# A change to a kernel

A Trainium2 kernel in raw Bass. Each change is traced through the code before it is run; then its result is given, and at the end why.

## The inputs

From the reference program:

~~~python
D_MODEL = 1024
BATCH = 1
SEQ = 256
DEPTH = 2
DEC_BATCH = 8
DEC_SEQ = 4
PAST_LEN = 256
PAGE_SIZE = 128
HEAD_DIM = 64
H_A = 8
H_B = 8
KV_B = 2
G_B = H_B // KV_B
H_IDX = 8
D_IDX = 64
MOBA_BLOCK = 256
MOBA_TOPK = 3
DSA_TOPK = 256
NUM_BUCKETS = 32
MAX_DISTANCE = 128
D_CONV = D_MODEL
CONV_W = 3
N_GROUPS = 4
EXPERTS_PER_GROUP = 8
N_EXPERTS = N_GROUPS * EXPERTS_PER_GROUP
EXPERT_TOPK = 2
D_EXPERT = D_MODEL // 2
EXPERT_ROWS = 128
MOBA_Q_CHUNK = 32
DSA_Q_CHUNK = 128
LN_EPS = 1e-5
N_ATTN_LAYERS = (DEPTH + 1) // 2
N_CONV_LAYERS = DEPTH // 2
ATTN_COLS = (H_A * HEAD_DIM, H_A * HEAD_DIM, H_A * HEAD_DIM,
             H_B * HEAD_DIM, KV_B * HEAD_DIM, KV_B * HEAD_DIM,
             H_IDX * D_IDX, D_IDX, H_IDX)
ATTN_SPLITS = tuple(int(s) for s in np.cumsum(ATTN_COLS)[:-1])
ATTN_IN = sum(ATTN_COLS)
ATTN_OUT = (H_A + H_B) * HEAD_DIM
kernel_name = 'hybrid_moba_dsa_shortconv_hmoe_step'
F32 = jnp.float32
~~~

The reference program's inputs, by name, type and shape:

~~~text
x_prompt: float32 [1, 256, 1024]
x_sample: float32 [8, 4, 1024]
cache_k_a: float32 [1, 20, 128, 8, 64]
cache_v_a: float32 [1, 20, 128, 8, 64]
cache_k_b: float32 [1, 20, 128, 2, 64]
cache_v_b: float32 [1, 20, 128, 2, 64]
cache_k_idx: float32 [1, 20, 128, 64]
state_conv: float32 [1, 8, 2, 1024]
page_table: int32 [8, 2]
rel_bias: float32 [32, 16]
w_attn_in: float32 [1, 1024, 2888]
w_attn_out: float32 [1, 1024, 1024]
w_conv_in: float32 [1, 1024, 3072]
conv_w: float32 [1, 3, 1024]
w_conv_out: float32 [1, 1024, 1024]
w_router_group: float32 [2, 1024, 4]
b_router_group: float32 [2, 4]
w_router_expert: float32 [2, 1024, 32]
b_router_expert: float32 [2, 32]
w_exp_gate: float32 [2, 32, 1024, 512]
w_exp_up: float32 [2, 32, 1024, 512]
w_exp_down: float32 [2, 32, 512, 1024]
ln_g: float32 [2, 2, 1024]
ln_b: float32 [2, 2, 1024]
~~~

## The kernel

This version passes the check below. Parts that the changes do not touch are left out, as marked.

~~~python
import math
from contextlib import ExitStack
import numpy as np
import concourse.bass as bass
from concourse import mybir
F32 = mybir.dt.float32
I32 = mybir.dt.int32
U32 = mybir.dt.uint32
ALU = mybir.AluOpType
ACT = mybir.ActivationFunctionType
AX = mybir.AxisListType
D = 1024
DC = D // 128
SEQ = 256
DEC_B, DEC_T = 8, 4
NS = DEC_B * DEC_T
NTOK = SEQ + NS
TILES = [(0, 128), (128, 128), (256, NS)]
STEPS = (0, 2, 1)
DEPTH = 2
ALPHA = (2 * DEPTH) ** 0.25
EPS = 1e-5
PAST, PAGE = 256, 128
N_PAGES = PAST // PAGE
NK_S = PAST + DEC_T
HD, HA, HB, KVB, HI = 64, 8, 8, 2, 8
HEADS = HA + HB
TOPK_P = 64
TOPK_S = 65
ROUNDS_P = TOPK_P // 8
ROUNDS_S = -(-TOPK_S // 8)
PADS_S = ROUNDS_S * 8 - TOPK_S
IDX_SCALE = 1.0 / math.sqrt(64 * HI)
QK_SCALE = 1.0 / math.sqrt(HD)
NEG, TAKEN = -1e30, -3e38
NE, NG, EPG, FE = 32, 4, 8, 512
FC = FE // 128
CAP = 64
PASSES = -(-NTOK // CAP)
SLOTS = PASSES * NE * CAP
DIST0 = PAST + DEC_T - 1
TABLE_W = 388
W_BLOCKS = [(2304, 512), (2816, 72), (0, 512), (512, 512), (1024, 512), (1536, 512), (2048, 256)]
QA, KA, QB, KB, QI, KI, KBS = 0, 4, 8, 12, 13, 17, 18
PROJ = ([(0, 128 * c, 128, QI + c, None, None) for c in range(4)]
# ... lines 46 to 51 left out
P_KI, P_IDX, P_VA, P_KB, P_END = 5, 8, 18, 24, 27
P_MOBA = 19
PROJ_END = [sum(1 for p in PROJ if p[0] <= k) for k in range(len(W_BLOCKS))]
C_ID, C_TRI, C_ONE, C_IOTA, C_STAY = 0, 128, 256, 384, 512
C_REP, C_PAT, C_HM, C_NEW, C_OH = 512, 768, 832, 840, 904
C_END = C_OH + TABLE_W
# ... lines 58 to 83 left out
def build(nc, t):
    with ExitStack() as ctx:
        build_in(nc, t, ctx)
def build_in(nc, t, ctx):
    def sem(name):
        return ctx.enter_context(nc.semaphore(name))
    TOTAL = 53200
    mem = ctx.enter_context(nc.sbuf_tensor("mem", [128, TOTAL], F32))
    def region(lo, hi):
        at = [lo]
        def take(*dims):
            n = int(np.prod(dims))
            a = mem[:, at[0]:at[0] + n]
            at[0] += n + n % 2
            assert at[0] <= hi, (lo, hi, at[0])
            names = "abcd"[:len(dims)]
            if len(dims) > 1:
                sizes = {x: d for x, d in zip(names[:-1], dims)}
                a = a.rearrange("p (" + " ".join(names) + ") -> p " + " ".join(names), **sizes)
            return a
        return take
    SLOT = 3 * DC * FE
    S0 = TOTAL - 3 * SLOT
    WORK = 9536
    common = region(0, WORK)
    CST = common(C_STAY)
    X = common(3, D)
    XT = common(DC, NTOK)
    LNP = common(2, D)
    WR = common(DEPTH, DC, NG + NE)
    RBI = common(DEPTH, NG + NE)
    SLOTI, SLOTQ, TOKI, IDXC, FLAG = common(6), common(6), common(2, 3, 2), common(2), common(2)
    TOKF, IDXG, IDXY, HITS = common(3, 2), common(NE // 2), common(NE // 2), common(NE // 2)
    ZERO = common(2 * SLOTS // 128)
    NEGH, L8, GT, GATE, EF, RK, QQ, SLOTF = common(1), common(8), common(6), common(6), common(6), common(6), common(6), common(6)
    TOP8, GIX, EIX, GSUM, RR, DEN = common(8), common(8), common(8), common(3), common(3), common(3)
    HOT, HOTK, LG, PEN, RANKT = common(3, NE), common(6, NE), common(NG + NE), common(NG), common(2, NE)
    STATS, MV, VE, RSTD = common(12), common(3, 2), common(3), common(3)
    XT_BANKS, LG_BANKS, RK_BANKS = (5, 6), (0, 4, 2), (7, 1, 3)
    ID, TRI, ONE = CST[:, C_ID:C_ID + 128], CST[:, C_TRI:C_TRI + 128], CST[:, C_ONE:C_ONE + 128]
    IOTA, IOTA_PAIR = CST[:, C_IOTA:C_IOTA + NE], CST[:, C_IOTA:C_IOTA + 2 * CAP]
    slots = [mem[:, S0 + k * SLOT:S0 + (k + 1) * SLOT] for k in range(3)]
    WG = [s[:, 0:4096].rearrange("p (c f) -> p c f", c=DC) for s in slots]
    WU = [s[:, 4096:8192].rearrange("p (c f) -> p c f", c=DC) for s in slots]
    WD = [s[:, 8192:12288].rearrange("p (c n) -> p c n", c=FC) for s in slots]
    slot0 = region(S0, S0 + SLOT)
    WOUT, V, KTOK = slot0(DC, D), slot0(3, 648), slot0(3, 704)
    att = region(S0 + SLOT, TOTAL)
    WIN = [att(DC, 512) for _ in range(3)]
    att_rest = region(S0 + 2 * SLOT, TOTAL)
    QKVT, BM = att_rest(19, NTOK), att_rest(17, 256)
    PB, COMB = att_rest(5, 256), att_rest(4, 256)
    YT = XT
    sample = region(S0 + SLOT, S0 + SLOT + 3 * 4096)
    KRAW = [sample(N_PAGES, 704) for _ in range(2)]
    KTB = [sample(6, NK_S) for _ in range(2)]
    over_bm = region(S0 + 2 * SLOT + 19 * NTOK, TOTAL)
    KRAW.append(over_bm(N_PAGES, 704))
    VRAW = [sample(N_PAGES, 640) for _ in range(2)] + [over_bm(N_PAGES, 640) for _ in range(4)] + [a[:, :, 0:640] for a in KRAW[0:2]]
    OM = region(S0 + SLOT + 2 * N_PAGES * 704, S0 + 2 * SLOT)(2, 2, 512)
    QAS, QBS, QIS, PT = sample(4, DEC_B, 32), sample(DEC_B, 32), sample(DEC_B, 32), sample(4, 3, 128)
    RIS = [sample(NK_S) for _ in range(2)]
    work = region(WORK, S0)
    PTB, SELM, ACC, RELU = work(2, 2, 128), work(2, 256), work(2, 256), work(4, 256)
    YA = RELU
    SBIAS, SMASK, PS4, SCS = work(2, NK_S), work(NK_S), work(4, NK_S), work(NK_S + PADS_S)
    AC = work(C_END - C_STAY)
    TAB, RB = work(TABLE_W), work(17)
    MX, SUM, RIN = work(32), work(32), work(32)
    SMX, SSUM, SRIN, MX8, WVT, WV, WM, PGT, PN = work(4), work(4), work(4), work(8), work(8), work(2), work(2, 32), work(16), work(4, 32)
    REP, PAT, HM, NEW, OH = (AC[:, a - C_STAY:b - C_STAY] for a, b in (
        (C_REP, C_PAT), (C_PAT, C_HM), (C_HM, C_NEW), (C_NEW, C_OH), (C_OH, C_END)))
    NYP = 2
    moe = region(WORK, S0)
    HID, HT, YP, OHP = moe(2, FE), moe(2, FC, CAP), moe(NYP, D), moe(2, 3, 2 * CAP)
    XROW = moe(2, D)
    XG = XROW[:, 0, :]
    XT2 = XT.rearrange("p c n -> p (c n)")
    XGT = [a.rearrange("p (c n) -> p c n", c=DC) for a in (XT2[:, 0:DC * 2 * CAP], XT2[:, DC * 2 * CAP:2 * DC * 2 * CAP])]
    YG = region(WORK, S0)(6, D)
    WC = [slots[2 * (k // 3)][:, 4096 * (k % 3):4096 * (k % 3 + 1)].rearrange("p (c n) -> p c n", c=DC) for k in range(6)]
    WCO = region(S0 + SLOT, TOTAL)(DC, D)
    ULT = region(S0 + SLOT + 8192, TOTAL)(D)
    cv = region(WORK, S0)
    ZT, UB, HSB, CB = cv(DC, NTOK), cv(2, SEQ + 2 + DEC_B * 6), cv(2, NTOK), cv(2, NTOK)
    behind_yg = region(WORK + 6 * D, S0)
    SCT, UL = behind_yg(DC, 19), behind_yg(DC, 18)
    SCW = X[NS:NS + 19, 2, :]
    bank = [ctx.enter_context(nc.psum_tensor(f"bank{i}", [128, 512], F32)) for i in range(8)]
    SHIFTS = 16
    N_BIAS = 128 // SHIFTS + 9
    table_d = nc.dram_tensor("bias_table", [SHIFTS, 17, TABLE_W], F32).ap()
    ROW0, ROW1, NROWS, NOWHERE = 2 * NTOK + 1, 1, 3 * NTOK + 1, 4 * NTOK + 1
    xrows_d = [nc.dram_tensor(f"x_rows{i}", [NTOK, D], F32).ap() for i in range(DEPTH)]
    slot_tok_d = [nc.dram_tensor(f"slot_token{i}", [SLOTS, 2], I32).ap() for i in range(DEPTH)]
    yrows_d = [nc.dram_tensor(f"y_rows{i}", [NROWS, D], F32).ap() for i in range(DEPTH)]
    def token_rows(table, k, lo, n):
        if k == 0:
            return table[ROW0 + lo:ROW0 + lo + n]
        return table[ROW1:ROW1 + 2 * NTOK].rearrange("(t two) d -> t two d", two=2)[lo:lo + n, 0, :]
# ... lines 184 to 188 left out
    xT_psum, xT_evac, proj_psum, proj_evac = (sem(n) for n in ("xT_psum", "xT_evac", "proj_psum", "proj_evac"))
# ... lines 190 to 195 left out
    kt_psum, kt_evac, k_new, q_zero, q_cut, smp_S, smp_Sevac, smp_relu = (
        sem(n) for n in ("kt_psum", "kt_evac", "k_new", "q_zero", "q_cut", "smp_S", "smp_Sevac", "smp_relu"))
# ... lines 198 to 216 left out
    def linker(eng, own):
        n = [0]
        def link(ins):
            n[0] += 1
            ins.then_inc(own, 1)
            eng.wait_ge(own, n[0])
        return link
    def wait(eng, s, value):
        if isinstance(value, int) and value <= 0:
            return
        eng.wait_ge(s, value)
    def number(i, u):
        return 6 * i + u
    ORDER = [(2, 1, 0), (0, 2, 1)]
    def slot_of(layer, u):
        return ORDER[layer][u % 3]
    def slot_loads(layer, i, u):
        before = sum(1 for e in range(layer * NE) if slot_of(0, e) == slot_of(layer, u))
        return 16 * (before + 2 * i + u // 3 + 1)
    def store_count(layer, q):
        return 16 * (layer * (NPAIR // NYP) + q // NYP + 1)
    NPAIR = NE // 2
    def row_loads(layer, q):
        return 16 * (layer * (NPAIR // 2) + q // 2 + 1)
    AHEAD, NP, NSB = 4, 5, 2
    S_BANKS = (0, 1)
    def t_bank(u):
        return 2 + u % 2 if u < 2 * HA else 2
    def o_bank(u):
        return 4 + (u // 4) % 2 if u < 2 * HA else 3
    KEY_BANK = 7
    def proj_bank(g):
        return 4 + g % 4 if g < P_MOBA else 6 + g % 2
# ... lines 250 to 254 left out
    def load_batch(eng, b, caches, buf, done):
        for pg in range(N_PAGES):
            page = eng.value_load(PGT[0:1, b * N_PAGES + pg:b * N_PAGES + pg + 1].bitcast(I32), min_val=0, max_val=n_phys - 1)
            for cache, lo, n in caches:
                eng.dma_start(buf[:, pg, lo:lo + n], cache[page]).then_inc(done, 16)
# ... lines 260 to 264 left out
    def _(sp):
# ... lines 266 to 269 left out
        for k, (lo, n) in enumerate(W_BLOCKS):
# ... lines 271 to 276 left out
        def load_ln(k):
            sp.dma_start(LNP[:, 0, :], t["ln_g"][k // 2, k % 2].partition_broadcast(128)).then_inc(ld_ln, 16)
            sp.dma_start(LNP[:, 1, :], t["ln_b"][k // 2, k % 2].partition_broadcast(128)).then_inc(ld_ln, 16)
        load_ln(0)
        sp.wait_ge(proj_evac, len(PROJ))
        sp.dma_start(t["new_v_a_prompt"].rearrange(flat).rearrange(tiled, p=128), V[:, 0:2, 0:512]).then_inc(st_rows, 16)
        sp.dma_start(t["new_v_b_prompt"].rearrange(flat).rearrange(tiled, p=128), V[:, 0:2, 512:640]).then_inc(st_rows, 16)
# ... lines 284 to 295 left out
        sp.dma_start(t["new_k_idx_sample"].rearrange("l b t d -> (l b t) d"), KTOK[0:NS, 2, 640:704]).then_inc(st_rows, 16)
        for b in range(2, DEC_B):
            wait(sp, kt_psum, 3 * (b - 2))
            if b == 2:
                sp.wait_ge(att_scored, 2 * HA)
            load_batch(sp, b, k_caches, KRAW[b % 3], ld_k[b % 3])
        for b in range(6, DEC_B):
            sp.wait_ge(kt_psum, 3 * (b + 1))
            load_batch(sp, b, v_caches, VRAW[b], ld_v)
# ... lines 305 to 308 left out
        def load_gate_up(layer, e):
            i, u = e // 6, e % 6
            k = slot_of(layer, u)
            if e >= 3:
                sp.wait_ge(gu_psum, NE * layer + e - 2)
            sp.dma_start(WG[k], t["w_exp_gate"][layer, e].rearrange("(p c) f -> p c f", c=DC)).then_inc(ld_wg[k], 16)
            sp.dma_start(WU[k], t["w_exp_up"][layer, e].rearrange("(p c) f -> p c f", c=DC)).then_inc(ld_wu[k], 16)
        def load_down(layer, e):
            i, u = e // 6, e % 6
            k = slot_of(layer, u)
            if e >= 3:
                sp.wait_ge(dn_psum, NE * layer + e - 2)
            sp.dma_start(WD[k], t["w_exp_down"][layer, e].rearrange("(c p) n -> p c n", p=128)).then_inc(ld_wd[k], 16)
        def load_expert(layer, e):
            load_gate_up(layer, e)
            load_down(layer, e)
# ... lines 325 to 348 left out
        def load_outputs(layer):
            for k in range(NYP):
                sp.wait_ge(st_y[k], store_count(layer, NPAIR - NYP + k))
            for j in range(6):
                i = STEPS[j // 2]
                lo, n = TILES[i]
                sp.dma_start(YG[0:n, j, :], token_rows(yrows_d[layer], j % 2, lo, n)).then_inc(ld_y[j], 16)
# ... lines 356 to 362 left out
        def load_conv(half, parts=range(3)):
            for part in parts:
                lo = part * D + half * 512
                sp.dma_start(WC[3 * half + part], w_cv[:, :, lo:lo + 512]).then_inc(ld_wc[half], 16)
# ... lines 367 to 391 left out
        sp.wait_ge(st_out, 80)
    @block.gpsimd
    def _(pool):
        nc.gpsimd.memset(ZERO.bitcast(I32), NOWHERE).then_inc(zero_set, 1)
        nc.gpsimd.memset(NEGH, -0.5).then_inc(zero_set, 1)
        pool.wait_ge(zero_set, 2)
        nc.gpsimd.memset(TOKF, 1.0)
        for k, (row, step) in enumerate(((ROW0, 1), (ROW1, 2))):
            nc.gpsimd.iota(TOKI[:, k, :, 0].bitcast(I32), pattern=[[128, 3]], base=0, channel_multiplier=1)
            last = nc.gpsimd.iota(TOKI[:, k, :, 1].bitcast(I32), pattern=[[128 * step, 3]], base=row, channel_multiplier=step)
        last.then_inc(zero_set, 1)
        pool.wait_ge(zero_set, 3)
        nc.gpsimd.tensor_scalar(TOKF[:, :, 0], TOKI[:, 0, :, 0].bitcast(I32), float(-2 * NTOK), None, ALU.add).then_inc(zero_set, 1)
        def skew(offset, dims):
            return bass.AP(tensor=table_d.tensor, offset=offset, ap=dims)
        pitch = 17 * TABLE_W
        pool.wait_ge(ld_win[2], 16)
# ... lines 409 to 415 left out
                               skew(DIST0 - PAST + 8 * g * TABLE_W, [[TABLE_W, 8], [pitch - 1, 4], [1, NK_S]])).then_inc(ld_bias, 16)
        pool.dma_start(SMASK[0:NS, :], skew(DIST0 - PAST + 16 * TABLE_W, [[0, 8], [pitch - 1, 4], [1, NK_S]])).then_inc(ld_bias, 16)
        for layer in range(DEPTH):
            pool.dma_start(slot_tok_d[layer].rearrange("(p n) o -> p (n o)", p=128), ZERO.bitcast(I32)).then_inc(st_zero, 16)
        for i in range(DEPTH):
            pool.dma_start(WR[:, i, :, 0:NG], t["w_router_group"][i].rearrange("(c p) n -> p c n", p=128)).then_inc(ld_small, 16)
            pool.dma_start(WR[:, i, :, NG:NG + NE], t["w_router_expert"][i].rearrange("(c p) n -> p c n", p=128)).then_inc(ld_small, 16)
            pool.dma_start(RBI[:, i, 0:NG], t["b_router_group"][i].partition_broadcast(128)).then_inc(ld_small, 16)
            pool.dma_start(RBI[:, i, NG:NG + NE], t["b_router_expert"][i].partition_broadcast(128)).then_inc(ld_small, 16)
        def combine_mask(u):
            h, qt = HA + u // 2, u % 2
            n = 128 * (qt + 1)
            if u == 0:
                pool.wait_ge(ld_bias, 16 * N_BIAS)
            pool.wait_ge(sel_ready, qt + 1)
            wait(pool, att_scored, 2 * HA + u - 3)
            nc.gpsimd.tensor_tensor(COMB[:, u % 4, 0:n], BM[:, h, 256 - n:256] if qt == 0 else BM[:, h, 0:n],
                                    SELM[:, qt, 0:n], ALU.add).then_inc(comb_ready, 1)
        def new_keys(b):
            lo = SEQ + DEC_T * b
            wait(pool, smp_S, b - 1)
            nc.gpsimd.tensor_copy(KTB[b % 2][:, 0:4, PAST:NK_S], QKVT[:, KA:KA + 4, lo:lo + DEC_T])
            nc.gpsimd.tensor_copy(KTB[b % 2][:, 4, PAST:NK_S], QKVT[:, KB, lo:lo + DEC_T])
            nc.gpsimd.tensor_copy(KTB[b % 2][0:64, 5, PAST:NK_S], QKVT[0:64, KI, lo:lo + DEC_T]).then_inc(k_new, 1)
        for u in range(4):
            combine_mask(u)
        pool.wait_ge(proj_evac, P_END)
        for b in range(DEC_B):
            new_keys(b)
            for u in (4 + 2 * b, 5 + 2 * b):
                if u < 2 * HB:
                    combine_mask(u)
        pool.wait_ge(ld_pt, 16)
        pool.wait_ge(att_Oevac, HEADS // 2)
        for v in range(2, 4):
            load_batch(pool, v, v_caches, VRAW[v], ld_v_pool)
        def rstd(k):
            for j, i in enumerate(STEPS):
                n = TILES[i][1]
                pool.wait_ge(ln_stat, 3 * k + j + 1)
                nc.gpsimd.tensor_tensor(RSTD[0:n, i:i + 1], VE[0:n, i:i + 1], NEGH[0:n], ALU.pow).then_inc(ln_rstd, 1)
        def experts(layer):
            base = NE * layer
            s = more[layer]
            pool.wait_ge(ln_done, 6 * layer + 3)
            nc.gpsimd.memset(XROW, 0.0).then_inc(zero_set, 1)
            pool.wait_ge(zero_set, 5 + layer)
            pool.wait_ge(st_x, 48 * (layer + 1))
            def gather(q):
                Q = NPAIR * layer + q
                pool.wait_ge(ix_ready, Q + 1)
                wait(pool, xg_T, Q - 1)
                pool.indirect_dma_start(
                    out=XROW[:, q % 2, :], out_offset=None, in_=xrows_d[layer],
                    in_offset=bass.IndirectOffsetOnAxis(ap=IDXG[:, q:q + 1].bitcast(I32), axis=0),
                    bounds_check=NTOK - 1, oob_is_err=False).then_inc(xr_ld[q % 2], 16)
            def scatter(q):
                pool.wait_ge(y_evac, base + 2 * q + 2)
                pool.indirect_dma_start(
                    out=yrows_d[layer], out_offset=bass.IndirectOffsetOnAxis(ap=IDXY[:, q:q + 1].bitcast(I32), axis=0),
                    in_=YP[:, q % NYP, :], in_offset=None,
                    bounds_check=NROWS - 1, oob_is_err=False).then_inc(st_y[q % NYP], 16)
            LAG = 3
# ... lines 479 to 487 left out
            with pool.If(full > 0):
# ... lines 489 to 494 left out
                with pool.Fori(1, PASSES) as r:
                    with pool.Fori(0, NE) as e:
# ... lines 497 to 500 left out
                        pool.indirect_dma_start(
                            out=XG[0:CAP, :], out_offset=None, in_=xrows_d[layer],
                            in_offset=bass.IndirectOffsetOnAxis(ap=IDXC[0:CAP, 0:1].bitcast(I32), axis=0),
                            bounds_check=NTOK - 1, oob_is_err=False).then_inc(s["gath"], 16)
                        pool.wait_ge(s["y"], n + 1)
                        pool.sem_inc(pool_passed, 1)
# ... lines 507 to 520 left out
    def _(act):
        def copy(out, in_):
            return nc.scalar.copy(out, in_)
        def silu(out, in_):
            return nc.scalar.activation(out, in_, ACT.Silu)
        act.wait_ge(rb_zero, 1)
        act.dma_start(RB[0:32, 0:16], t["rel_bias"]).then_inc(ld_rb, 16)
        act.dma_start(PGT[0:1, :].bitcast(I32), t["page_table"].rearrange("(o b) n -> o (b n)", o=1)).then_inc(ld_pt, 16)
        def evac_xT(k, steps=range(3)):
            for j in steps:
                lo, n = TILES[STEPS[j]]
                for half in range(2):
                    act.wait_ge(xT_psum, 6 * k + 2 * j + half + 1)
                    copy(XT[:, 4 * half:4 * half + 4, lo:lo + n],
                         bank[XT_BANKS[half]][:, :].rearrange("p (c n) -> p c n", c=4)[:, :, 0:n]).then_inc(xT_evac, 1)
        def route(layer):
            for j, i in enumerate(STEPS):
                lo, rows = TILES[i]
                act.wait_ge(ln_done, 6 * layer + j + 1)
                act.dma_start(xrows_d[layer][lo:lo + rows], X[0:rows, i, :]).then_inc(st_x, 16)
                evac_xT(2 * layer + 1, [j])
                m, n = 3 * layer + j, TILES[i][1]
                act.wait_ge(ro_top, 2 * m + 1)
                nc.scalar.activation(L8[0:n, 0:NG], L8[0:n, 0:NG], ACT.Exp, bias=GT[0:n, 0:1],
                                     accum_out=GSUM[0:n, i:i + 1]).then_inc(ro_exp, 1)
                act.wait_ge(ro_top, 2 * m + 2)
                nc.scalar.activation(RR[0:n, i:i + 1], TOP8[0:n, 1:2], ACT.Exp, bias=GT[0:n, 1:2]).then_inc(ro_exp, 1)
        evac_xT(0)
        def store_table():
            act.wait_ge(tab_psum, 1)
            copy(TAB[0:17, :], bank[7][0:17, 0:TABLE_W]).then_inc(tab_sb, 1)
            act.wait_ge(tab_sb, 1)
            for lo, n in ((0, 16), (16, 1)):
                act.dma_start(table_d[:, lo:lo + n, :].rearrange("p h n -> h p n"),
                              TAB[lo:lo + n, :].unsqueeze(1).to_broadcast([n, SHIFTS, TABLE_W])).then_inc(st_tab, 16)
        def evac_proj(g):
            _, _, n, chunk, tile, col = PROJ[g]
            act.wait_ge(proj_psum, g + 1)
            src = bank[proj_bank(g)]
            if (tile, n) == (2, 512):
                for r in range(4):
                    last = copy(V[0:NS, 2, n // 4 * r:n // 4 * (r + 1)], src[NS * r:NS * r + NS, 0:n // 4])
                last.then_inc(proj_evac, 1)
            elif chunk is None:
                rows = TILES[tile][1]
                copy(V[0:rows, tile, col:col + n], src[0:rows, 0:n]).then_inc(proj_evac, 1)
            elif chunk == KB:
                copy(QKVT[:, KB, :], src[:, 0:NTOK])
                copy(QKVT[0:64, KBS, :], src[64:128, 0:NTOK])
                copy(QKVT[64:128, KBS, :], src[0:64, 0:NTOK]).then_inc(proj_evac, 1)
            elif chunk == KI:
                copy(QKVT[0:64, KI, :], src[0:64, 0:NTOK])
                copy(QKVT[64:128, KI, :], src[0:64, 0:NTOK]).then_inc(proj_evac, 1)
            else:
                copy(QKVT[:, chunk, :], src[:, 0:NTOK]).then_inc(proj_evac, 1)
        def relu_idx(i):
            n = 128 * (i // HI + 1)
            act.wait_ge(idx_psum, i + 1)
            wait(act, idx_acc, i - 3)
            nc.scalar.activation(RELU[:, i % 4, 0:n], bank[i % 4][:, 0:n], ACT.Relu).then_inc(idx_relu, 1)
        def exps(u):
            n = 128 * (u % 2 + 1)
            act.wait_ge(att_scored, u + 1)
            nc.scalar.activation(PB[:, u % NP, 0:n], PB[:, u % NP, 0:n], ACT.Exp, bias=MX[:, u:u + 1], scale=-1.0,
                                 accum_out=SUM[:, u:u + 1]).then_inc(att_exp, 1)
        def evac_T(u):
            act.wait_ge(att_T, u + 1)
            wait(act, att_O, u - 1)
            copy(PTB[:, u % 2, 0:u % 2 + 1, :], bank[t_bank(u)][:, 0:128 * (u % 2 + 1)].rearrange("p (a b) -> p a b", b=128)).then_inc(att_Tevac, 1)
        def evac_O(c):
            act.wait_ge(att_O, 4 * c + 4)
            y = YA[:, c, :] if c < HA // 2 else YT[:, c, 0:SEQ]
            copy(y, bank[o_bank(4 * c)][:, 0:SEQ]).then_inc(att_Oevac, 1)
        def unit(u):
            evac_T(u)
            if u + AHEAD < 2 * HEADS:
                exps(u + AHEAD)
            if u % 4 == 0 and u > 0:
                evac_O(u // 4 - 1)
# ... lines 600 to 613 left out
        def evac_keys(b, j):
            wait(act, smp_S, b - 1)
            act.wait_ge(kt_psum, 3 * b + j + 1)
            src = bank[KEY_BANK][:, :].rearrange("p (a b) -> p a b", b=128)
            if j < 2:
                copy(KTB[b % 2][:, 0:4, 128 * j:128 * j + 128], src).then_inc(kt_evac, 1)
            else:
                copy(KTB[b % 2][:, 4, 0:PAST], src[:, 0:2, :])
                copy(KTB[b % 2][0:64, 5, 0:PAST], src[0:64, 2:4, :]).then_inc(kt_evac, 1)
        def relu_sample(g):
            act.wait_ge(smp_S, 4 * g + 4)
            nc.scalar.activation(RIS[g], bank[6][:, 0:NK_S], ACT.Relu).then_inc(smp_relu, 1)
# ... lines 626 to 644 left out
        for mixer in range(2):
            act.wait_ge(smp_yT, mixer + 1)
            copy(YT[:, 4 * mixer:4 * mixer + 4, SEQ:NTOK],
                 bank[4 + mixer][:, 0:4 * NS].rearrange("p (c n) -> p c n", c=4)).then_inc(smp_y, 1)
        def experts(layer):
            base = NE * layer
            def gathered(i, v):
                Q = base // 2 + 3 * i + v
                v = (3 * i + v) % 2
                act.wait_ge(xg_T, Q + 1)
                wait(act, gu_psum, 2 * Q - 2)
                for half in range(2):
                    last = copy(XGT[v][:, 4 * half:4 * half + 4, :],
                                bank[half][:, 0:8 * CAP].rearrange("p (c n) -> p c n", c=4))
                last.then_inc(xg_evac, 1)
            def output(i, u):
                e = number(i, u)
                E, k, q = base + e, u % 2, e // 2
                act.wait_ge(dn_psum, E + 1)
                wait(act, st_y[q % NYP], store_count(layer, q) - 16)
                for half in range(2):
                    last = copy(YP[CAP * k:CAP * k + CAP, q % NYP, 512 * half:512 * half + 512],
                                bank[6 + k][CAP * half:CAP * half + CAP, :])
                last.then_inc(y_evac, 1)
            def step(i, u, before, nxt):
                E, k = base + number(i, u), u % 2
                act.wait_ge(gu_psum, E + 1)
                wait(act, ht_T, E - 1)
                silu(HID[CAP:2 * CAP, k, :], bank[2 + k][0:CAP, :]).then_inc(silu_done, 1)
                if nxt is not None:
                    gathered(*nxt)
                if before is not None:
                    output(*before)
# ... lines 678 to 711 left out
        for j in range(DC):
            k = j % 2
            act.wait_ge(cv_psum, 3 * j + 1)
            wait(act, cv_u, j - 1)
            copy(HSB[:, k, :], bank[3 * k][:, 0:NTOK]).then_inc(cv_h, 1)
        act.wait_ge(cv_lT, 1)
        copy(ULT[0:18, 0:512], bank[6][0:18, :])
# ... lines 719 to 722 left out
    def _(dve):
        link = linker(dve, dve_own)
        V_ = nc.vector
# ... lines 726 to 728 left out
        def evac_ktok(g):
            dve.wait_ge(ktok_psum, g + 1)
            i, part = g // 2, g % 2
            n = TILES[i][1]
            lo, cols = (0, 512) if part == 0 else (512, 192)
            V_.tensor_copy(KTOK[0:n, i, lo:lo + cols], bank[4 + g % 3][0:n, 0:cols]).then_inc(ktok_evac, 1)
# ... lines 735 to 745 left out
        def select_top(scores, rounds, rows):
            for _ in range(rounds):
                link(V_.max(MX8[0:rows, :], scores))
                link(V_.match_replace(scores, MX8[0:rows, :], scores, TAKEN))
        def select_prompt(r):
            qt = r // ROUNDS_P
            n = 128 * (qt + 1)
            acc = ACC[:, qt, 0:n]
            if r % ROUNDS_P == 0:
                link(V_.scalar_tensor_tensor(acc, acc, IDX_SCALE, BM[:, 16, 128:256] if qt == 0 else BM[:, 16, :], ALU.mult, ALU.add))
            select_top(acc, 1, 128)
            if r % ROUNDS_P == ROUNDS_P - 1:
                V_.tensor_scalar(SELM[:, qt, 0:n], acc, TAKEN / 2, NEG, ALU.is_ge, ALU.mult).then_inc(sel_ready, 1)
        def score(u):
            h, qt = u // 2, u % 2
            n = 128 * (qt + 1)
            dve.wait_ge(att_S, u + 1)
            wait(dve, att_T, u - NP + 1)
            if h < HA:
                bias = BM[:, h, 128:256] if qt == 0 else BM[:, h, :]
            else:
                dve.wait_ge(comb_ready, u - 2 * HA + 1)
                bias = COMB[:, u % 4, 0:n]
            V_.tensor_tensor_reduce(PB[:, u % NP, 0:n], bank[S_BANKS[u % NSB]][:, 0:n], bias, -QK_SCALE, 3e38,
                                    ALU.add, ALU.min, MX[:, u:u + 1]).then_inc(att_scored, 1)
        def norm(u):
            n = 128 * (u % 2 + 1)
            dve.wait_ge(att_exp, u + 1)
            link(V_.reciprocal(RIN[:, u:u + 1], SUM[:, u:u + 1]))
            V_.tensor_scalar(PB[:, u % NP, 0:n], PB[:, u % NP, 0:n], RIN[:, u:u + 1], None, ALU.mult).then_inc(att_p, 1)
        def weigh_heads():
            dve.wait_ge(w_psum, 1)
            for g in range(2):
                link(V_.tensor_tensor(WVT, bank[3][:, 8 * g:8 * g + 8], HM, ALU.mult))
                link(V_.tensor_reduce(WV[:, g:g + 1], WVT, AX.X, ALU.add))
                V_.tensor_scalar(WM[:, g, :], PAT[:, 32 * g:32 * g + 32], WV[:, g:g + 1], None, ALU.mult).then_inc(w_mat, 1)
        def cut_queries():
            dve.wait_ge(proj_evac, P_END)
            V_.memset(QAS, 0.0)
            V_.memset(QBS, 0.0).then_inc(q_zero, 1)
            dve.wait_ge(q_zero, 1)
            for h in range(HA):
                p, c = 64 * (h % 2), h // 2
                kv = 64 * (h // (HB // KVB))
                def cut(lo, chunk):
                    return QKVT[lo:lo + 64, chunk, SEQ:NTOK].rearrange("p (b q) -> p b q", b=DEC_B)
                V_.tensor_copy(QAS[p:p + 64, c, :, 4 * h:4 * h + 4], cut(p, QA + c))
                V_.tensor_copy(QBS[kv:kv + 64, :, 4 * h:4 * h + 4], cut(p, QB + c))
                last = V_.tensor_copy(QIS[0:64, :, 4 * h:4 * h + 4], cut(p, QI + c))
            last.then_inc(q_cut, 1)
        def bias_sample(g):
            dve.wait_ge(smp_S, 4 * g + 4)
            link(V_.tensor_tensor_reduce(PS4[:, g, :], bank[4][:, 0:NK_S], SBIAS[:, 0, :], QK_SCALE, -3e38,
                                         ALU.add, ALU.max, SMX[:, g:g + 1]))
            V_.tensor_scalar(SMX[:, g:g + 1], SMX[:, g:g + 1], -1.0, None, ALU.mult).then_inc(smp_scored, 1)
            V_.tensor_tensor(PS4[:, 2 + g, :], bank[5][:, 0:NK_S], SBIAS[:, 1, :], ALU.add).then_inc(smp_Sevac, 1)
        for r in range(2 * ROUNDS_P):
            select_prompt(r)
        weigh_heads()
        for u in range(AHEAD):
            score(u)
        for u in range(2 * HEADS):
            norm(u)
            if u + AHEAD < 2 * HEADS:
                score(u + AHEAD)
            if u == 2 * HA - 1:
                cut_queries()
            if 2 * HA <= u < 2 * HA + 2:
                for g in range(3):
                    evac_ktok(3 * (u - 2 * HA) + g)
            if u == 2 * HA + 9:
                bias_sample(0)
        bias_sample(1)
        def norm_sample(j):
            g = j % 2
            dve.wait_ge(smp_exp, j + 1)
            link(V_.reciprocal(SRIN[:, j:j + 1], SSUM[:, j:j + 1]))
            link(V_.tensor_scalar(PS4[:, j, :], PS4[:, j, :], SRIN[:, j:j + 1], None, ALU.mult))
            V_.tensor_tensor(PN[:, j, :].rearrange("p (b q) -> p b q", b=DEC_B),
                             PS4[:, j, PAST:NK_S].unsqueeze(1).to_broadcast([128, DEC_B, DEC_T]),
                             NEW[:, 32 * g:32 * g + 32].rearrange("p (b q) -> p b q", b=DEC_B), ALU.mult).then_inc(smp_p, 1)
        norm_sample(0)
        norm_sample(1)
        dve.wait_ge(sc_psum, 1)
        V_.memset(SCS[0:NS, NK_S:NK_S + PADS_S], -TAKEN)
        link(V_.scalar_tensor_tensor(SCS[0:NS, 0:NK_S], bank[7][0:NS, 0:NK_S], IDX_SCALE, SMASK[0:NS, :], ALU.mult, ALU.add))
        select_top(SCS[0:NS, :], ROUNDS_S, NS)
        V_.tensor_scalar(SMASK[0:NS, :], SCS[0:NS, 0:NK_S], TAKEN / 2, NEG, ALU.is_ge, ALU.mult).then_inc(sc_mask, 1)
        mask = HM.unsqueeze(2).to_broadcast([128, 8, HD])
        for g in range(2):
            dve.wait_ge(smp_O, g + 1)
# ... lines 837 to 846 left out
        for g in range(2):
            dve.wait_ge(smp_O, 2 + g + 1)
            for kv in range(KVB):
                heads = slice(HB // KVB * kv, HB // KVB * (kv + 1))
                last = V_.tensor_tensor(OM[:, 1, g, :].rearrange("p (h d) -> p h d", h=HB)[:, heads, :],
                                        bank[6 + g][:, HD * kv:HD * kv + HD].unsqueeze(1).to_broadcast([128, HB // KVB, HD]),
                                        mask[:, heads, :], ALU.mult)
            last.then_inc(smp_cut, 1)
        def norm_rows(k, j):
            i = STEPS[j]
            n = TILES[i][1]
            x = X[0:n, i, :]
            V_.bn_stats(STATS[0:n, 0:6], X[0:n, i, 0:512])
            link(V_.bn_stats(STATS[0:n, 6:12], X[0:n, i, 512:D]))
            link(V_.bn_aggr(MV[0:n, i, :], STATS[0:n, :]))
            V_.tensor_scalar(VE[0:n, i:i + 1], MV[0:n, i, 1:2], EPS, None, ALU.add).then_inc(ln_stat, 1)
            dve.wait_ge(ld_ln, 32 * (k + 1))
            link(V_.scalar_tensor_tensor(x, x, MV[0:n, i, 0:1], LNP[0:n, 0, :], ALU.subtract, ALU.mult))
            dve.wait_ge(ln_rstd, 3 * k + j + 1)
            V_.scalar_tensor_tensor(x, x, RSTD[0:n, i:i + 1], LNP[0:n, 1, :], ALU.mult, ALU.add).then_inc(ln_done, 1)
        def mixed(layer, j):
            i = STEPS[j]
            n = TILES[i][1]
            dve.wait_ge(op_psum, 3 * layer + j + 1)
            parts = ([bank[2 * i + half][:, :] for half in range(2)] if n == 128
                     else [bank[4][NS * r:NS * r + NS, 0:D // 4] for r in range(4)])
            for r, y in enumerate(parts):
                w = D // len(parts)
                x = X[0:n, i, w * r:w * r + w]
                last = V_.scalar_tensor_tensor(x, x, ALPHA, y, ALU.mult, ALU.add)
            link(last)
            norm_rows(2 * layer, j)
# ... lines 879 to 902 left out
        def rank(layer, j):
            i = STEPS[j]
            n = TILES[i][1]
            dve.wait_ge(ro_rank, 3 * layer + j + 1)
            link(V_.tensor_tensor(RANKT[0:n], bank[RK_BANKS[j]][0:n, 0:NE].unsqueeze(1).to_broadcast([n, 2, NE]),
                                  HOTK[0:n, 2 * i:2 * i + 2, :], ALU.mult))
            link(V_.tensor_reduce(RK[0:n, 2 * i:2 * i + 2], RANKT[0:n], AX.X, ALU.add))
        def choose_rows(layer, i, v):
            q = 3 * i + v
            Q = NE // 2 * layer + q
# ... lines 913 to 926 left out
        def find_rows(layer, q):
            Q = NPAIR * layer + q
            dve.wait_ge(ix_psum, Q + 1)
            found = bank[q % 2]
            link(V_.tensor_scalar(HITS[:, q:q + 1], found[:, 1:2], -0.5, 1.5, ALU.mult, ALU.add))
            V_.tensor_scalar(IDXG[:, q:q + 1].bitcast(I32), found[:, 0:1], HITS[:, q:q + 1], float(2 * NTOK), ALU.mult, ALU.add)
            V_.tensor_scalar(IDXY[:, q:q + 1].bitcast(I32), found[:, 0:1], float(NOWHERE), None, ALU.add).then_inc(ix_ready, 1)
        def route(layer):
# ... lines 935 to 969 left out
            def hidden(i, u, q):
                E, k = base + number(i, u), u % 2
                dve.wait_ge(silu_done, E + 1)
                h = HID[CAP:2 * CAP, k, :]
                V_.tensor_tensor(h, h, bank[2 + k][CAP:2 * CAP, :], ALU.mult).then_inc(h_done, 1)
                if q is not None:
                    find_rows(layer, q)
                dve.wait_ge(ht_T, E + 1)
                wait(dve, dn_psum, E - 1)
                V_.tensor_copy(HT[:, k, :, :], bank[4 + k][:, 0:FC * CAP].rearrange("p (f n) -> p f n", f=FC)).then_inc(ht_evac, 1)
# ... lines 980 to 1012 left out
        for j in range(DC):
# ... lines 1014 to 1021 left out
            V_.tensor_tensor(us[:, :, 2:6], HSB[:, k, SEQ:NTOK].rearrange("p (b q) -> p b q", b=DEC_B),
                             gate_c[:, SEQ:NTOK].rearrange("p (b q) -> p b q", b=DEC_B), ALU.mult).then_inc(cv_u, 1)
            dve.wait_ge(cv_u, j + 1)
            w = [SCT[:, j, 16 + i:17 + i] for i in range(3)]
            V_.tensor_copy(UL[:, j, 0:2], up[:, SEQ:SEQ + 2])
            V_.tensor_copy(UL[:, j, 2:18].rearrange("p (b w) -> p b w", b=DEC_B), us[:, :, 4:6])
            link(V_.tensor_scalar(cp, up[:, 0:SEQ], w[0], None, ALU.mult))
            link(V_.tensor_scalar(cs, us[:, :, 0:4], w[0], None, ALU.mult))
            for i in (1, 2):
                link(V_.scalar_tensor_tensor(cp, up[:, i:i + SEQ], w[i], cp, ALU.mult, ALU.add))
                link(V_.scalar_tensor_tensor(cs, us[:, :, i:i + 4], w[i], cs, ALU.mult, ALU.add))
            V_.tensor_tensor(ZT[:, j, :], CB[:, k, :], bank[3 * k + 1][:, 0:NTOK], ALU.mult).then_inc(cv_z, 1)
        route(1)
        experts(1)
    @block.tensor
    def _(pe):
        mm = nc.tensor.matmul
        def tr(out, in_, n):
            return nc.tensor.transpose(out, in_, ID[0:n, 0:n] if n is not None else ID[CAP:2 * CAP, CAP:2 * CAP])
        def bias_table():
            pe.wait_ge(ld_rb, 32)
            mm(bank[7][0:17, 0:TABLE_W], RB[0:33, :], OH[0:33, :], start=True, stop=True).then_inc(tab_psum, 1)
        def transpose_x(k, steps=range(3)):
            for j in steps:
                i = STEPS[j]
                n = TILES[i][1]
                for half in range(2):
                    m = 6 * k + 2 * j + half
                    wait(pe, xT_evac, m - 1)
                    for c in range(4):
                        last = tr(bank[XT_BANKS[half]][:, 128 * c:128 * c + n], X[0:n, i, 128 * (4 * half + c):128 * (4 * half + c + 1)], n)
                    last.then_inc(xT_psum, 1)
# ... lines 1054 to 1057 left out
        def project_in(g):
            load, lo, n, chunk, tile, _ = PROJ[g]
            if g == 0 or PROJ[g - 1][0] != load:
                pe.wait_ge(ld_win[load % 3], 16 * (load // 3 + 1))
            wait(pe, proj_evac, g - 3 if g < P_MOBA else g - 1)
            w = WIN[load % 3][:, :, lo:lo + n]
            out = bank[proj_bank(g)]
            for c in range(DC):
                if (tile, n) == (2, 512):
                    for r in range(4):
                        last = mm(out[NS * r:NS * r + NS, 0:n // 4], XT[:, c, SEQ:NTOK], w[:, c, n // 4 * r:n // 4 * (r + 1)],
                                  start=c == 0, stop=c == DC - 1)
                elif chunk is None:
                    tok, rows = TILES[tile]
                    last = mm(out[0:rows, 0:n], XT[:, c, tok:tok + rows], w[:, c, :], start=c == 0, stop=c == DC - 1)
                else:
                    last = mm(out[0:n, 0:NTOK], w[:, c, :], XT[:, c, :], start=c == 0, stop=c == DC - 1)
            last.then_inc(proj_psum, 1)
        def keys_to_tokens(g):
            (lo, n), part = TILES[g // 2], g % 2
            wait(pe, ktok_evac, g - 2)
            out = bank[4 + g % 3]
            if part == 0:
                for c in range(4):
                    last = tr(out[0:n, 128 * c:128 * c + 128], QKVT[:, KA + c, lo:lo + n], 128)
            else:
                tr(out[0:n, 0:128], QKVT[:, KB, lo:lo + n], 128)
                last = tr(out[0:n, 128:192], QKVT[0:64, KI, lo:lo + n], 64)
            last.then_inc(ktok_psum, 1)
        def index_scores(i):
            qt, h = i // HI, i % HI
            p, n = 64 * (h % 2), 128 * (qt + 1)
            wait(pe, idx_relu, i - 3)
            mm(bank[i % 4][:, 0:n], QKVT[p:p + 64, QI + h // 2, 128 * qt:128 * qt + 128], QKVT[p:p + 64, KI, 0:n],
               start=True, stop=True).then_inc(idx_psum, 1)
        def scores(u):
            h, qt = u // 2, u % 2
            n, p = 128 * (qt + 1), 64 * (h % 2)
            if h < HA:
                q, k = QA + h // 2, KA + h // 2
            else:
                b = h - HA
                q, k = QB + b // 2, KB if b % 2 == b // (HB // KVB) else KBS
            wait(pe, att_scored, u - NSB + 1)
            mm(bank[S_BANKS[u % NSB]][:, 0:n], QKVT[p:p + 64, q, 128 * qt:128 * qt + 128], QKVT[p:p + 64, k, 0:n],
               start=True, stop=True).then_inc(att_S, 1)
        def transpose_p(u):
            pe.wait_ge(att_p, u + 1)
            wait(pe, att_Tevac, u - 1 if u < 2 * HA else u)
            for kt in range(u % 2 + 1):
                last = tr(bank[t_bank(u)][:, 128 * kt:128 * kt + 128], PB[:, u % NP, 128 * kt:128 * kt + 128], 128)
            last.then_inc(att_T, 1)
        def values(u):
            h, qt = u // 2, u % 2
            pe.wait_ge(att_Tevac, u + 1)
            if u % 4 == 0:
                wait(pe, att_Oevac, u // 4 - 1 if u <= 2 * HA else u // 4)
            col = 64 * h if h < HA else 512 + 64 * ((h - HA) // (HB // KVB))
            out = bank[o_bank(u)][64 * (h % 2):64 * (h % 2) + 64, 128 * qt:128 * qt + 128]
            for kt in range(qt + 1):
                last = mm(out, V[:, kt, col:col + 64], PTB[:, u % 2, kt, :], start=kt == 0, stop=kt == qt)
            last.then_inc(att_O, 1)
        def unit(u):
            if u + AHEAD == 2 * HA:
                pe.wait_ge(proj_evac, P_KB)
            if u + AHEAD < 2 * HEADS:
                scores(u + AHEAD)
            transpose_p(u)
            if u >= 1:
                if u - 1 == 2 * HA:
                    pe.wait_ge(proj_evac, P_END)
                values(u - 1)
        for g in range(P_MOBA):
# ... lines 1131 to 1135 left out
            if g == P_IDX:
                pe.wait_ge(proj_evac, P_KI)
            if P_IDX <= g < P_IDX + HI:
                index_scores(2 * (g - P_IDX))
# ... lines 1140 to 1143 left out
        last.then_inc(w_psum, 1)
        pe.wait_ge(proj_evac, P_VA - 2)
        for u in range(AHEAD):
            scores(u)
        for k in range(P_END - P_MOBA):
            project_in(P_MOBA + k)
            if k == 0:
                pe.wait_ge(proj_evac, P_VA)
                pe.wait_ge(w_mat, 2)
            unit(2 * k)
            unit(2 * k + 1)
        def transpose_keys(b, j):
            pe.wait_ge(ld_k[b % 3], 16 * 3 * N_PAGES * (b // 3 + 1))
            wait(pe, kt_evac, 3 * b + j)
            out = bank[KEY_BANK]
            if j < 2:
                for c in range(4):
                    last = tr(out[:, 128 * c:128 * c + 128], KRAW[b % 3][:, j, 128 * c:128 * c + 128], 128)
            else:
                for pg in range(N_PAGES):
                    tr(out[:, 128 * pg:128 * pg + 128], KRAW[b % 3][:, pg, 512:640], 128)
                    last = tr(out[0:64, 256 + 128 * pg:384 + 128 * pg], KRAW[b % 3][:, pg, 640:704], 128)
            last.then_inc(kt_psum, 1)
        def scores_sample(b):
            pe.wait_ge(kt_evac, 3 * b + 3)
            pe.wait_ge(k_new, b + 1)
            if b == 0:
                pe.wait_ge(q_cut, 1)
                pe.wait_ge(ktok_evac, 6)
            if b == 4:
                pe.wait_ge(smp_Sevac, 1)
                pe.wait_ge(smp_relu, 1)
            rows = slice(32 * (b % 4), 32 * (b % 4) + 32)
            for c in range(4):
                mm(bank[4][rows, 0:NK_S], QAS[:, c, b, :], KTB[b % 2][:, c, :], start=c == 0, stop=c == 3)
            mm(bank[5][rows, 0:NK_S], QBS[:, b, :], KTB[b % 2][:, 4, :], start=True, stop=True)
            mm(bank[6][rows, 0:NK_S], QIS[0:64, b, :], KTB[b % 2][0:64, 5, :], start=True, stop=True).then_inc(smp_S, 1)
        pe.wait_ge(proj_evac, P_END)
        for b in range(DEC_B):
            unit(2 * HA + 2 * b)
            if b == 0:
                pe.wait_ge(att_Oevac, HA // 2)
                for g in range(3):
                    keys_to_tokens(g)
            transpose_keys(b, 0)
            unit(2 * HA + 2 * b + 1)
            if b == 0:
                for g in range(3, 6):
                    keys_to_tokens(g)
            transpose_keys(b, 1)
            if b > 0:
                scores_sample(b - 1)
            transpose_keys(b, 2)
        values(2 * HEADS - 1)
        scores_sample(DEC_B - 1)
        def project_small(feat, w):
            lo = TILES[2][0]
            for c in range(DC):
                for r in range(4):
                    last = mm(bank[4][NS * r:NS * r + NS, 0:D // 4], feat[:, c, lo:lo + NS],
                              w[:, c, D // 4 * r:D // 4 * (r + 1)], start=c == 0, stop=c == DC - 1)
            last.then_inc(op_psum, 1)
        def project(i, half, feat, w, chunks=range(DC)):
            lo, n = TILES[i]
            for c in chunks:
                rows = YA[:, c, lo:lo + n] if feat is YT and c < 4 and lo < SEQ else feat[:, c, lo:lo + n]
                last = mm(bank[2 * i + half][0:n, :], rows, w[:, c, 512 * half:512 * half + 512],
                          start=c == 0, stop=c == DC - 1)
            if half == 1 and chunks[-1] == DC - 1:
                last.then_inc(op_psum, 1)
        pe.wait_ge(kt_evac, 3 * DEC_B)
        pe.wait_ge(smp_relu, 2)
        pe.wait_ge(w_mat, 2)
# ... lines 1217 to 1219 left out
        def transpose_sample(j):
            pe.wait_ge(smp_p, j + 1)
            for kt in range(2):
                tr(bank[2 + j % 2][:, 128 * kt:128 * kt + 128], PS4[:, j, 128 * kt:128 * kt + 128], 128)
            tr(bank[2 + j % 2][0:NS, 256:384], PN[:, j, :], 128).then_inc(smp_T, 1)
        def values_sample(mixer, g, lo, n):
            for kt in range(3):
                for r in range(4):
                    rows = slice(32 * r, 32 * r + 32)
                    v = VRAW[4 * g + r][:, kt, lo:lo + n] if kt < 2 else V[0:NS, 2, lo:lo + n]
                    p = PT[:, 2 * mixer + g, kt, rows] if kt < 2 else PT[0:NS, 2 * mixer + g, 2, rows]
                    last = mm(bank[4 + 2 * mixer + g][rows, 0:n], p, v, start=kt == 0, stop=kt == 2)
            last.then_inc(smp_O, 1)
        def to_tokens(mixer):
            pe.wait_ge(smp_cut, 2 * mixer + 2)
            for c in range(4):
                for g in range(2):
                    last = mm(bank[4 + mixer][:, NS * c:NS * c + NS], OM[:, mixer, g, 128 * c:128 * c + 128],
                              PAT[:, 32 * g:32 * g + 32], start=g == 0, stop=g == 1)
            last.then_inc(smp_yT, 1)
# ... lines 1240 to 1261 left out
        def logits(layer, j):
            k, (lo, n) = 2 * layer + 1, TILES[STEPS[j]]
            pe.wait_ge(ln_done, 6 * layer + j + 1)
            transpose_x(k, [j])
            pe.wait_ge(xT_evac, 6 * k + 2 * j + 2)
            for c in range(DC):
                last = mm(bank[LG_BANKS[j]][0:n, 0:NG + NE], XT[:, c, lo:lo + n], WR[:, layer, c, :], start=c == 0, stop=c == DC - 1)
            last.then_inc(ro_psum, 1)
        def ranks(layer, j):
            pe.wait_ge(ro_hot, 3 * layer + j + 1)
            out, (_, n) = bank[RK_BANKS[j]], TILES[STEPS[j]]
            for q in range(j):
                rows = TILES[STEPS[q]][1]
                mm(out[0:n, 0:NE], ONE[0:rows, 0:n], HOT[0:rows, STEPS[q], :], start=q == 0, stop=False)
            last = mm(out[0:n, 0:NE], TRI[0:n, 0:n], HOT[0:n, STEPS[j], :], start=j == 0, stop=True)
            if j == 2:
                for q in range(3):
                    rows = TILES[STEPS[q]][1]
                    last = mm(out[0:1, NE:2 * NE], ONE[0:rows, 0:1], HOT[0:rows, STEPS[q], :], start=q == 0, stop=q == 2)
            last.then_inc(ro_rank, 1)
# ... lines 1282 to 1297 left out
        def experts(layer):
            base = NE * layer
            def chunk(x, c):
                return x.rearrange("n (p c) -> n p c", c=DC)[:, :, c]
            def gate_up(x, wg, wu, out, up_ready=None):
                for c in range(DC):
                    mm(out[0:CAP, :], x[:, c, :], wg[:, c, :], start=c == 0, stop=c == DC - 1)
                    if c == 0 and up_ready is not None:
                        pe.wait_ge(*up_ready)
                    last = mm(out[CAP:2 * CAP, :], x[:, c, :], wu[:, c, :], start=c == 0, stop=c == DC - 1)
                return last
            def transpose_h(h, out):
                for f in range(FC):
                    last = tr(out[:, CAP * f:CAP * f + CAP], h[:, 128 * f:128 * f + 128], None)
                return last
            def down(h, wd, out):
                for f in range(FC):
                    for half in range(2):
                        last = mm(out[CAP * half:CAP * half + CAP, :], h[:, f, :], wd[:, f, 512 * half:512 * half + 512],
                                  start=f == 0, stop=f == FC - 1)
                return last
            def find_rows(q):
                Q = NPAIR * layer + q
                pe.wait_ge(oh_ready, Q + 1)
                for j, (_, n) in enumerate(TILES):
                    last = mm(bank[q % 2][:, 0:2], OHP[0:n, q % 2, j, :], TOKF[0:n, j, :], start=j == 0, stop=j == 2)
                last.then_inc(ix_psum, 1)
            def gathered(q):
                Q = NPAIR * layer + q
                pe.wait_ge(xr_ld[q % 2], row_loads(layer, q))
                wait(pe, xg_evac, Q)
                pe.wait_ge(ix_ready, min(Q + 2, NPAIR * (layer + 1)))
                for c in range(DC):
                    last = tr(bank[c // 4][:, 2 * CAP * (c % 4):2 * CAP * (c % 4 + 1)], chunk(XROW[:, q % 2, :], c), 2 * CAP)
                last.then_inc(xg_T, 1)
            def output(i, u):
                E, k, s = base + number(i, u), u % 2, slot_of(layer, u)
                pe.wait_ge(ht_evac, E + 1)
                wait(pe, y_evac, E - 1)
                pe.wait_ge(ld_wd[s], slot_loads(layer, i, u))
                down(HT[:, k, :, :], WD[s], bank[6 + k]).then_inc(dn_psum, 1)
# ... lines 1339 to 1420 left out
_INS = ["x_prompt", "x_sample", "cache_k_a", "cache_v_a", "cache_k_b", "cache_v_b", "cache_k_idx", "state_conv", "page_table",
        "rel_bias", "w_attn_in", "w_attn_out", "w_conv_in", "conv_w", "w_conv_out", "w_router_group", "b_router_group",
        "w_router_expert", "b_router_expert", "w_exp_gate", "w_exp_up", "w_exp_down", "ln_g", "ln_b"]
_OUTS = [("y_prompt", (1, SEQ, D)), ("y_sample", (DEC_B, DEC_T, D)),
# ... lines 1425 to 1430 left out
def kernel(**inputs):
# ... lines 1432 to 1438 left out
    for name, a in arrays.items():
        t[name] = nc.dram_tensor(name, a.shape, mybir.dt.from_np(a.dtype), kind="ExternalInput").ap()
    for name, shape in _OUTS:
        t[name] = nc.dram_tensor(name, shape, F32, kind="ExternalOutput").ap()
# ... lines 1443 to 1446 left out
~~~

## The check

Each version is built for the chip and then run in the instruction-level simulator with its race detector on. The run must end, and the outputs must be finite and agree with the reference within bounds. A version can fail by a data race, a semaphore race, a deadlock, NaN or inf, wrong values, a read of memory that it has not written, or a refusal by the build. The simulator fills memory that was never written with NaN and refuses most reads of bytes that still belong to an earlier tile.

## Change 1, to the kernel above

~~~diff
--- before.py
+++ after.py
@@ -437,6 +437,9 @@
             nc.gpsimd.tensor_copy(KTB[b % 2][:, 0:4, PAST:NK_S], QKVT[:, KA:KA + 4, lo:lo + DEC_T])
             nc.gpsimd.tensor_copy(KTB[b % 2][:, 4, PAST:NK_S], QKVT[:, KB, lo:lo + DEC_T])
             nc.gpsimd.tensor_copy(KTB[b % 2][0:64, 5, PAST:NK_S], QKVT[0:64, KI, lo:lo + DEC_T]).then_inc(k_new, 1)
+        pool.wait_ge(proj_evac, P_VA)
+        nc.gpsimd.memset(QAS, 0.0)
+        nc.gpsimd.memset(QBS, 0.0).then_inc(q_zero, 1)
         for u in range(4):
             combine_mask(u)
         pool.wait_ge(proj_evac, P_END)
@@ -779,20 +782,17 @@
                 link(V_.tensor_tensor(WVT, bank[3][:, 8 * g:8 * g + 8], HM, ALU.mult))
                 link(V_.tensor_reduce(WV[:, g:g + 1], WVT, AX.X, ALU.add))
                 V_.tensor_scalar(WM[:, g, :], PAT[:, 32 * g:32 * g + 32], WV[:, g:g + 1], None, ALU.mult).then_inc(w_mat, 1)
-        def cut_queries():
-            dve.wait_ge(proj_evac, P_END)
-            V_.memset(QAS, 0.0)
-            V_.memset(QBS, 0.0).then_inc(q_zero, 1)
-            dve.wait_ge(q_zero, 1)
-            for h in range(HA):
-                p, c = 64 * (h % 2), h // 2
-                kv = 64 * (h // (HB // KVB))
-                def cut(lo, chunk):
-                    return QKVT[lo:lo + 64, chunk, SEQ:NTOK].rearrange("p (b q) -> p b q", b=DEC_B)
-                V_.tensor_copy(QAS[p:p + 64, c, :, 4 * h:4 * h + 4], cut(p, QA + c))
-                V_.tensor_copy(QBS[kv:kv + 64, :, 4 * h:4 * h + 4], cut(p, QB + c))
-                last = V_.tensor_copy(QIS[0:64, :, 4 * h:4 * h + 4], cut(p, QI + c))
-            last.then_inc(q_cut, 1)
+        def cut_query(h):
+            if h == 0:
+                dve.wait_ge(q_zero, 1)
+                dve.wait_ge(proj_evac, P_KB)
+            p, c = 64 * (h % 2), h // 2
+            kv = 64 * (h // (HB // KVB))
+            def cut(lo, chunk):
+                return QKVT[lo:lo + 64, chunk, SEQ:NTOK].rearrange("p (b q) -> p b q", b=DEC_B)
+            V_.tensor_copy(QAS[p:p + 64, c, :, 4 * h:4 * h + 4], cut(p, QA + c))
+            V_.tensor_copy(QBS[kv:kv + 64, :, 4 * h:4 * h + 4], cut(p, QB + c))
+            V_.tensor_copy(QIS[0:64, :, 4 * h:4 * h + 4], cut(p, QI + c)).then_inc(q_cut, 1)
         def bias_sample(g):
             dve.wait_ge(smp_S, 4 * g + 4)
             link(V_.tensor_tensor_reduce(PS4[:, g, :], bank[4][:, 0:NK_S], SBIAS[:, 0, :], QK_SCALE, -3e38,
@@ -808,8 +808,8 @@
             norm(u)
             if u + AHEAD < 2 * HEADS:
                 score(u + AHEAD)
-            if u == 2 * HA - 1:
-                cut_queries()
+            if HA <= u < 2 * HA:
+                cut_query(u - HA)
             if 2 * HA <= u < 2 * HA + 2:
                 for g in range(3):
                     evac_ktok(3 * (u - 2 * HA) + g)
@@ -1168,7 +1168,7 @@
             pe.wait_ge(kt_evac, 3 * b + 3)
             pe.wait_ge(k_new, b + 1)
             if b == 0:
-                pe.wait_ge(q_cut, 1)
+                pe.wait_ge(q_cut, HA)
                 pe.wait_ge(ktok_evac, 6)
             if b == 4:
                 pe.wait_ge(smp_Sevac, 1)
~~~

### Trace

1. The hunks in order.
 - Pool, after `new_keys`: adds `pool.wait_ge(proj_evac, P_VA)`, then memsets of `QAS` and `QBS`, the second incrementing `q_zero`.
 - DVE: `cut_queries()` becomes `cut_query(h)`. The memsets go, and so does the wait on `proj_evac` at `P_END`. At `h == 0` there are waits on `q_zero` 1 and `proj_evac` `P_KB`. Every head increments `q_cut`.
 - DVE main loop: the cut runs at u = 8..15, one head per unit, instead of once at u = 15.
 - PE `scores_sample(0)`: waits for `q_cut` at `HA` = 8 instead of 1.

2. Semaphore counts. Eight `cut_query` calls, u = 8 to 15, each add 1, so `q_cut` ends at 8 = `HA`, which `pe.wait_ge(q_cut, HA)` meets. `q_zero` has one increment, on the `QBS` memset, and one waiter at 1. That increment is on the second of two Pool memsets. Does it cover the first? The two write the same partitions, and the Trainium skill's page on GPSIMD says that each core takes its share of N before its share of N+1 and that an instruction completes when all eight cores are done, so each core's `QAS` share precedes its `QBS` share. No cross-core read lies between them. The counts close.

3. Operands. An fp32 Pool memset into SBUF is legal, as `memset(XROW, 0.0)` already is on that engine. No PSUM is touched. The DVE copies are unchanged in shape.

4. Where `QAS` and `QBS` lie. `sample = region(S0 + SLOT, S0 + SLOT + 3 * 4096)` hands out, counted from `S0 + SLOT` in fp32 columns:
 - `KRAW` 2 × 1408: 0 to 2816
 - `KTB` 2 × 1560: 2816 to 5936
 - `VRAW` 2 × 1280: 5936 to 8496
 - `QAS` 4 × 8 × 32 = 1024: 8496 to 9520
 - `QBS` 256: 9520 to 9776
 - `QIS` 256: 9776 to 10032

 `att = region(S0 + SLOT, TOTAL)` gives `WIN` three slots of 8 × 512 = 4096 from the same base: `WIN[0]` 0 to 4096, `WIN[1]` 4096 to 8192, `WIN[2]` 8192 to 12288. So `QAS` and `QBS` cover columns 304 to 1584 of `WIN[2]`: chunk c = 0 from 304, all of c = 1 and c = 2, and c = 3 up to 48.

5. Who uses `WIN[2]`, and until when? `w = WIN[load % 3]` gives it loads 2 and 5. `W_BLOCKS[5]` is (1536, 512) and `W_BLOCKS[2]` is (0, 512). Most of `PROJ` is left out, so the group numbers come from the printed constants. `P_KI` = 5 closes four QI groups and KI. `P_IDX` = 8 closes three more, consistent with the eight weight columns of the 72-wide block over three token tiles. Four QA and four KA groups take 8..15, and the V_A tiles take 16, 17 and 18. `P_VA` = 18 is then the count after the two prompt tiles, and `P_MOBA` = 19 follows the sample tile. QB takes 19..22 and KB 23, which gives `P_KB` = 24; three V_B tiles reach `P_END` = 27. All the printed counts fit, including `pe.wait_ge(proj_evac, P_KB)` just before the first score that needs QB and KB.

6. So the four QB groups 19..22 read load 5 out of `WIN[2]`. Does the new Pool wait come after them? It is for `proj_evac` 18, which is reached when group 17 has been evacuated. Group 18 reads load 4 in `WIN[1]` and is harmless. Group 19 is issued by `project_in(P_MOBA + 0)`. Its waits are `ld_win[2]` at 16 × (5 // 3 + 1) = 32 and `proj_evac` at g - 1 = 18. Pool and PE are therefore released by the same value 18, with no edge between them. Groups 20, 21 and 22 follow at `proj_evac` 19, 20 and 21, interleaved with attention units, all after the Pool wait may have been met.

7. What do the colliding bytes look like? `project_in(19)` runs `mm(out[0:n, 0:NTOK], w[:, c, :], XT[:, c, :])` for c = 0..7 with `w = WIN[2][:, :, lo:lo + n]`. Four 128-column groups cover all 512 columns, so chunks 1 and 2 are overwritten in each of them, and chunks 0 and 3 in part. The Pool memsets write zeros to those bytes on all partitions.

8. Could another wait on Pool hold the memset back? Above it on Pool stand the bias-table DMAs, the zero-slot DMAs and the router loads. The printed waits are `zero_set` and `ld_win[2]` at 16, the latter being load 2 and not load 5. Some lines (409 to 415) are left out, but they set up the table reads before the projections' end. Nothing printed there names `proj_evac` at 23 or more, the count that would mean group 22 was done. The following `combine_mask(0)` waits on `ld_bias` and `sel_ready`, but after the memsets.

9. Load 5's DMA is a second party. Its issue line sits in lines 271 to 276, left out, so its wait is not known. Group 19 may not start before it lands, while the Pool wait for 18 names no `ld_win[2]` at 32. Hence that DMA write and the memset are not ordered either by any printed line. The finding of step 6 does not depend on this.

10. What did the removed block give? `cut_queries` waited for `P_END` = 27 before its memsets, which put them after groups 19..22 had been evacuated. The moved memset lost that, and the new `P_KB` wait sits on DVE and guards only the copies.

11. Remaining places. The DVE copies wait for 24, so groups 19..22 have finished with `WIN[2]` and QB is in `QKVT`; their overlap with `WIN[2]` closes there. Can DVE, standing at u = 8, block the evacuation of group 23? PE issues `project_in(23)` at k = 4 after unit 7, and it needs `proj_evac` 22. Where ACT places `evac_proj(23)` is in lines 600 to 613, left out, so no deadlock can be claimed. It would also lie later than group 19.

12. Forecast. The first fault met is at group 19: Pool writes `WIN[2]` while PE reads the QB weights there and nothing orders the two. The race detector should report it whatever the timing. Wrong QB projections would be the further consequence if the run went on. A data race is expected.

Verdict before the run: it fails with a data race (chance of passing: 3 in 100).

### Result

The version failed with a data race.

~~~text
RaceCondition: Single-core race (core 0)
WRITE(mem) without proper synchronization with prior op WRITE(mem) that updates ld_win2 to 32, but this WRITE only waited on ld_win2 >= 16. The prior op is SDMA packets on HWDGE queue of SP (qSPDynamicHW) engines 0,1,2,3,4,5,6,7,8,9,10,11,12,13,14,15 (#9 on engine 0).
Prior Instruction I-64 :  SP DMACopy wait:S[proj_psum]>=12 out=[dt.float32@mem_set+36816:[[53200, 128], [512, 8], [1, 512]]] in=[dt.float32@w_attn_in_set+1536:[[2888, 128], [369664, 8], [1, 512]]] queue=qSPDynamicHW mode=Copy oob_is_err=True cce_op=AluOpType.bypass single_packet=False ant_dge_precooked=True  update:S[ld_win2]+=16
Current Instruction I-1198 :  PL Memset wait:S[proj_evac]>=18 out=[dt.float32@mem_set+37120:[[53200, 128], [1, 1024]]] mode=Const constant=0 
~~~

## Trying a fix

Step 9 names this pair: the waiting Pool `Memset` (`proj_evac` 18, `ld_win2` 16) against I-64, load 5's write of `WIN[2]` completing at 32. Step 6's QB reads need the same cure: `proj_evac` 23. `cut_query` also needs only 23.

~~~diff
--- before.py
+++ after.py
@@ -438,5 +438,5 @@
             nc.gpsimd.tensor_copy(KTB[b % 2][:, 4, PAST:NK_S], QKVT[:, KB, lo:lo + DEC_T])
             nc.gpsimd.tensor_copy(KTB[b % 2][0:64, 5, PAST:NK_S], QKVT[0:64, KI, lo:lo + DEC_T]).then_inc(k_new, 1)
-        pool.wait_ge(proj_evac, P_VA)
+        pool.wait_ge(proj_evac, P_KB - 1)
         nc.gpsimd.memset(QAS, 0.0)
         nc.gpsimd.memset(QBS, 0.0).then_inc(q_zero, 1)
@@ -786,5 +786,5 @@
             if h == 0:
                 dve.wait_ge(q_zero, 1)
-                dve.wait_ge(proj_evac, P_KB)
+                dve.wait_ge(proj_evac, P_KB - 1)
             p, c = 64 * (h % 2), h // 2
             kv = 64 * (h // (HB // KVB))
~~~

Count 23 follows the evacuation of groups 19 to 22, hence load 5 and all its reads. The memsets stay before `combine_mask(1)`, which needs `att_scored` 14 and would otherwise deadlock with `cut_query(0)`. PE issues group 22 before unit 6, so DVE at u = 8 should find 23 reachable even if ACT evacuates after its two units. The left-out ACT order is the remaining risk. Chance of passing: 88 in 100.

The patched version passed the check.

The run confirms that the order at `proj_evac` 23 passes; the patched version was not run on a chip. The patch cures the fault and gives up the memsets' overlap with groups 18 to 22. That groups 19 to 22 are the readers of load 5 is inferred from the printed constants, since most of `PROJ` is left out. The DVE hunk was never run alone, so its need is unproven; `q_zero` already implies 23 there.

## Why change 1 failed

The deciding rule is that a DMA has landed only at its full semaphore count, from the Trainium skill's DMA page; here a wait at 16 vouches for load 2 and not for load 5. Before the change the removed wait at `P_END` protected the memsets, through the chain from landed load to matmul to evacuation.

A chip could be harmed too: zeros could land on QB weights still to be read, or the DMA could overwrite the cleared `QAS` (not run).

The trace in hindsight. Steps 4 to 6 and 9 decided it: the overlap of `QAS` with `WIN[2]`, the wait at 18 and the load. The message's addresses, 36816 and 37120, are 304 columns apart, as step 4 said.

Step 12 is false: "The first fault met is at group 19: Pool writes `WIN[2]` while PE reads". The message first names the load 5 DMA against the memset, the pair of step 9. The PE read pair lacks the same order, but no run shows it.

Step 9 rested on a left-out line. The result settles it: the DMA waits for `proj_psum` 12, and no wait of the memset covers its completion. The patched version waits on DVE for 23 and not for 24, so it does not answer step 11's question about group 23.

To carry over. When a memset moves earlier or to another engine, list every tile that used its bytes earlier, and check that its new place is ordered after both the last read of that tile and the last write to it, by a DMA or an engine.
